# A change to a kernel

A Trainium2 kernel in raw Bass. Each change is traced through the code before it is run; then its result is given, and at the end why.

## The inputs

From the reference program:

~~~python
D_MODEL = 1024
BATCH = 1
SEQ = 1024
DEPTH = 2
DEC_BATCH = 8
DEC_SEQ = 16
PAST_LEN = 1024
CHUNK = 64
Q_BLOCK = 128
N_EVEN = (DEPTH + 1) // 2
N_ODD = DEPTH // 2
DN_ALPHA = (2.0 * DEPTH) ** 0.25
DN_BETA = (8.0 * DEPTH) ** -0.25
LN_EPS = 1e-5
NORM_EPS = 1e-6
ROPE_THETA = 500000.0
MLA_HEADS = 8
MLA_Q_LORA = 256
MLA_KV_LORA = 256
MLA_NOPE = 64
MLA_ROPE = 32
MLA_V = 64
MLA_SCALE = (MLA_NOPE + MLA_ROPE) ** -0.5
RET_HEADS = 8
RET_DK = 64
RET_DV = 64
RET_THETA = 10000.0
GLA_HEADS = 4
GLA_DK = 64
GLA_DV = 128
GLA_LOW_RANK = 16
GLA_GATE_NORM = 16.0
SWA_HEADS = 8
SWA_KV_HEADS = 2
SWA_GROUP = SWA_HEADS // SWA_KV_HEADS
SWA_HD = 64
WINDOW = 128
WINDOW_CHUNKS = WINDOW // CHUNK
SWA_ROT = SWA_HD // 4
SWA_SCALE = SWA_HD ** -0.5
D_FF = 2816
CONV_W = 3
EVEN_SIZES = (MLA_Q_LORA, MLA_KV_LORA, MLA_ROPE, RET_HEADS * RET_DK, RET_HEADS * RET_DK, RET_HEADS * RET_DV, RET_HEADS * RET_DV)
IN_EVEN = sum(EVEN_SIZES)
IN_ODD = sum(ODD_SIZES)
~~~

The reference program's inputs, by name, type and shape:

~~~text
x_prompt: float32 [1, 1024, 1024]
x_sample: float32 [8, 16, 1024]
cache_mla_ckv: float32 [1, 8, 1024, 256]
cache_mla_kpe: float32 [1, 8, 1024, 32]
state_ret: float32 [1, 8, 8, 64, 64]
state_gla: float32 [1, 8, 4, 64, 128]
cache_swa_k: float32 [1, 8, 128, 2, 64]
cache_swa_v: float32 [1, 8, 128, 2, 64]
state_ffn_conv: float32 [2, 8, 2, 5632]
w_in_even: float32 [1, 1024, 2592]
mla_q_norm: float32 [1, 256]
mla_w_uq: float32 [1, 256, 768]
mla_kv_norm: float32 [1, 256]
mla_w_ukv: float32 [1, 256, 1024]
ret_norm: float32 [1, 512]
w_out_even: float32 [1, 1024, 1024]
w_in_odd: float32 [1, 1024, 2320]
gla_w_a2: float32 [1, 16, 256]
gla_b_a: float32 [1, 256]
gla_norm: float32 [1, 512]
swa_sinks: float32 [1, 8]
w_out_odd: float32 [1, 1024, 1024]
ffn_w_up: float32 [2, 1024, 5632]
ffn_conv_w: float32 [2, 3, 5632]
ffn_conv_b: float32 [2, 5632]
ffn_w_down: float32 [2, 2816, 1024]
ln_mix_g: float32 [2, 1024]
ln_mix_b: float32 [2, 1024]
ln_ffn_g: float32 [2, 1024]
ln_ffn_b: float32 [2, 1024]
~~~

## The kernel

This version passes the check below. Parts that the changes do not touch are left out, as marked.

~~~python
from contextlib import contextmanager
import numpy as np
import concourse.bass as bass
from concourse import mybir
F = mybir.dt.float32
R = mybir.dt.float32r
ACT = mybir.ActivationFunctionType
ALU = mybir.AluOpType
AX = mybir.AxisListType
P = 128
D = 1024
KD = D // P
SEQ = 1024
TP = SEQ // P
NT = TP + 1
TOK = NT * P
# ... lines 17 to 33 left out
        self.eng, self.sem, self.done, self.n, self.i, self.per = eng, sem, 0, 0, None, 0
# ... lines 35 to 40 left out
        self.done, self.n, self.per = self.done + self.n, 0, per
# ... lines 42 to 45 left out
        self.done, self.n, self.i = self.done + count * per, 0, None
class Ctx:
    def __init__(self, nc, A):
        self.nc, self.A = nc, A
# ... lines 50 to 55 left out
        return self.nc.alloc_sbuf_tensor_at(name, shape, R, offset=self.places[of])
    def sem(self, name):
        return self.nc.alloc_semaphore(name=name)
# ... lines 59 to 71 left out
        self.w_hi = c.sem(name + "_hi_done")
        self.w_split = [c.sem(f"{name}_split_{e}") for e in ("pool", "dve")]
    def load(self, sp, i=0, ks=None):
# ... lines 75 to 89 left out
    def wait(self, pe, k, i=0):
# ... lines 91 to 100 left out
        last = mm3(c.nc, out, (c.xTh[:, k, xs], c.xTl[:, k, xs]), (w.hi[:, k, cols], w.lo[:, k, cols]),
                   k == 0, k == KD - 1)
    return last
def phase_latents(c, M):
    nc, A, PS = c.nc, c.A, c.PS
# ... lines 106 to 114 left out
    (xh, wh, xlo, wlp, wlv, prj, ev, tr, tev, kp, kr, rs_in, rs_out, nd, ld, outs, dch, ach, kept) = (c.sem("lat_" + n) for n in names)
# ... lines 116 to 288 left out
def phase_mla_prompt(c, M):
    nc, A, PS = c.nc, c.A, c.PS
# ... lines 291 to 293 left out
    wq, wk, wl = M.wq, M.wk, M.wl
# ... lines 295 to 300 left out
    (wvl, rl, wtl, prj, pa, pd, kcp, sc, nms, ex, inv, scl, tr, ptd, pta, pv, ow, dch) = (c.sem("mla_" + s) for s in names)
# ... lines 302 to 320 left out
    def keys(r, x, a):
        K, first = (M.KT, TOK) if x == 0 else (KTb, SEQ)
# ... lines 323 to 333 left out
    with nc.Block() as block:
# ... lines 335 to 365 left out
        def _(pe):
# ... lines 367 to 389 left out
            def scores(u):
# ... lines 391 to 397 left out
                for a in range(0, n, 512):
                    K, first = keys(r, x, a)
# ... lines 400 to 441 left out
        def _(act):
            def piece(j):
# ... lines 444 to 447 left out
                elif kind == "k":
                    for y in range(2):
                        K, first = keys(r, y, g)
# ... lines 451 to 534 left out
    nc, A, PS = c.nc, c.A, c.PS
# ... lines 536 to 558 left out
    (ol_, vl0, vl1, qd, sc, nms, ex, tr, pt, pv, orr, otr, otd, uv, dch) = (c.sem("ms_" + s) for s in names)
    rcd = c.sem("ms_reciprocal")
    names = ("cache_hi", "cache_split", "kpe_hi", "kpe_split", "q_hi", "q_split", "own_mask")
    (chi, csp, khi, ksp, qhi, qsp, om) = (c.sem("ms_" + s) for s in names)
# ... lines 563 to 766 left out
        self.c, self.layer, self.base, self.size = c, layer, base, 99008
# ... lines 768 to 772 left out
    def at(self, name, offset, shape, dt=F):
        assert offset % 32 == 0 and offset + 4 * int(np.prod(shape[1:])) <= self.size, name
        return self.c.nc.alloc_sbuf_tensor_at(name, shape, dt, offset=self.base + offset)
# ... lines 776 to 787 left out
def phase_linear(c, block, ret, X, G):
    nc, A, PS = c.nc, c.A, c.PS
# ... lines 790 to 823 left out
    SN = c.sb(tag + "_s1", [DK, NB, P])
# ... lines 825 to 828 left out
    (cl, cu, qkr, vgr, tr, qkT, sc, ptr, kv, sr, pv, orr, sti, sto, td, vmr, s0l, outs, s1r, dch, ach, qz, s0u, scr, out1) = (c.sem(f"{tag}_{s}") for s in names)
# ... lines 830 to 836 left out
    if True:
# ... lines 838 to 1039 left out
        def _(dve):
# ... lines 1041 to 1064 left out
            def mask_and_state(n):
# ... lines 1066 to 1084 left out
                else:
# ... lines 1086 to 1094 left out
                    if ret:
                        full, g = SN[:].rearrange("p b v -> p (b v)"), rG[:, i, 1:2]
# ... lines 1097 to 1169 left out
def phase_swa(c, G):
    nc, A, PS = c.nc, c.A, c.PS
# ... lines 1172 to 1175 left out
    KT = c.sb("swa_kT", [P, TOK])
# ... lines 1177 to 1192 left out
    (cl, ckl, cvl, prj, cu, qkr, vr, tr, qkT, sc, nms, ex, ptt, ptd, pta, pv, ow, ko, outs, ost, dch, cpy, on) = (c.sem("swa_" + s) for s in names)
# ... lines 1194 to 1219 left out
    with nc.Block() as block:
# ... lines 1221 to 1279 left out
        def _(pe):
# ... lines 1281 to 1381 left out
            def sums(b):
                bank, tiles = SUMS[b]
                if b == 0:
                    pe.wait_ge(gt, 1)
                    pe.wait_ge(qkr, TILES)
                    pe.wait_ge(vr, TILES)
                if b == 1:
                    pe.wait_ge(qkT, TILES)
                    pe.wait_ge(qkl, 2 * TP)
                if b >= 2:
                    pe.wait_ge(suk, b - 1)
                for x, t in enumerate(tiles):
                    o = c.at["TRIS"] if t == TP else c.at["MID"]
                    last = nc.tensor.matmul(PS[:, bank, 256 * x:256 * x + 256], c.masks[:, o:o + P], G.eN[:, t, :], start=True, stop=True,
                                            skip_group_check=True)
                last.then_inc(su, 1)
# ... lines 1398 to 1545 left out
        def _(dve):
# ... lines 1547 to 1567 left out
            def halves_lo(n):
# ... lines 1569 to 1574 left out
                nc.vector.tensor_tensor(K1[HD:P, t, :], PS[0:64, 2, 2 * P:3 * P], K1[0:HD, t, :].bitcast(F), ALU.subtract).then_inc(qkl, 1)
# ... lines 1576 to 1582 left out
            def attend(m):
# ... lines 1584 to 1594 left out
                nc.vector.tensor_tensor(es[:, m % 2, r], s, nm[:, m % 2, r], ALU.add).then_inc(nms, 1)
# ... lines 1596 to 1627 left out
            dve.wait_ge(cl, 112)
            link(nc.vector.tensor_scalar(nsk[:], sk[:], -1.0, None, ALU.mult))
            for s in range(SLOTS):
# ... lines 1631 to 1641 left out
                if s == 15:
                    dve.wait_ge(ln, 1)
                    dve.wait_ge(lgk, NT)
                    nc.vector.scalar_tensor_tensor(G.eN[:].rearrange("p t n -> p (t n)"), G.eN[:].rearrange("p t n -> p (t n)"), 0.0,
                                                   G.eB[:].rearrange("p t n -> p (t n)"), ALU.min, ALU.subtract).then_inc(gt, 1)
# ... lines 1647 to 1653 left out
            for k in range(1, KD, 2):
                dve.wait_ge(G.w.w_hi, k + 1)
                nc.vector.tensor_tensor(G.w.lo[:, k, :], G.w.raw[:, k % 4, :], G.w.hi[:, k, :].bitcast(F), ALU.subtract).then_inc(G.w.w_split[1], 1)
class Norm:
    def __init__(self, c, tag, gain, bias):
# ... lines 1659 to 1665 left out
        self.ep, self.var, self.std, self.rs, self.nd, self.gd, self.xr = (c.sem(tag + s) for s in names)
    def set_eps(self, dve):
        self.nc.vector.memset(self.eps[:], LN_EPS).then_inc(self.ep, 1)
    def stats(self, dve, link, t):
# ... lines 1670 to 1674 left out
        dve.sem_inc(self.var, 1)
# ... lines 1676 to 1684 left out
    def rstd(self, dve, link, t):
# ... lines 1686 to 1689 left out
        dve.sem_inc(self.rs, 1)
# ... lines 1691 to 1693 left out
    def finish(self, dve, link, t, done):
# ... lines 1695 to 1697 left out
        self.nc.vector.scalar_tensor_tensor(x, x, mv, self.bias, ALU.mult, ALU.add).then_inc(done, 1)
# ... lines 1699 to 1706 left out
    def add_bias(self, eng, ops, t, done=None):
        eng.wait_ge(self.gd, t + 1)
        x = self.c.XM[:, t, :]
        ops.tensor_tensor(x, x, self.bias, ALU.add).then_inc(done or self.xr, 1)
def phase_trunk(c, block, layer, m, L):
    nc, A, PS = c.nc, c.A, c.PS
    tag = f"tk{layer}_"
    more = layer == 0
    AS_IS = 4 if layer == 0 else 0
    xTh, xTl, XM = c.xTh, c.xTl, c.XM
# ... lines 1717 to 1723 left out
    t1 = m.at(tag + "t1", 32768, [P, 4, 576])
# ... lines 1725 to 1727 left out
    T4 = m.at(tag + "t4", 60416, [P, 2, 4, 576], R)
    s1 = m.at(tag + "s1", 78848, [P, 2, 320])
    wraw = m.at(tag + "wraw", 81920, [P, 2, D])
    Sw = m.at(tag + "sums", 90112, [P, 4, 512])
    mx8 = m.at(tag + "mixT_last", 90112, [P, 2, KD, P], R)
    cw = m.at(tag + "cw", 98304, [P, 2, NJ * 4])
# ... lines 1734 to 1742 stand in the diff
    graw = (m.at(tag + "graw0", 83456, [P, TOK]), m.at(tag + "graw1", 78848, [P, TOK]))
    draw = (m.at(tag + "draw0", 88064, [P, D]), m.at(tag + "draw1", 92160, [P, D]))
    rest = nc.alloc_sbuf_tensor_at(tag + "resid", [P, NT, D], F, offset=c.places["xT_hi"])
    fg = m.at(tag + "ffn_gain", 9216, [P, D])
    fb = m.at(tag + "ffn_bias", 88064, [P, D])
    mnorm = Norm(c, tag + "m_", mgb[:, 0, :], mgb[:, 1, :])
    fnorm = Norm(c, tag + "f_", fg[:], fb[:])
    resid = A["x_in"] if layer == 0 else A["x1"]
    dst = A["x1"] if layer == 0 else A["o_y"]
    flat = lambda a, b: PS[:, a:b, :].rearrange("p b n -> p (b n)")
    names = ("gb_loaded", "x_used", "mix_transposed", "mixT_hi", "mixT_ready", "last_half", "projected",
             "x_transposed", "xT_hi", "xT_ready", "x_kept", "dve")
    (gl_, xu, mt, mh, ml, lh, om, xt, xh, xlo, xk, dch) = (c.sem(tag + s) for s in names)
    asis = c.sem(tag + "mix_as_is")
# ... lines 1757 to 1765 stand in the diff
    (d0l, d1l, g0l, g1l, dgh, dlp, dlv, rl, dm, ad, ra, outs, fch, fgl, fxt, fxh, fxlo, ys, fodd) = (c.sem(tag + s) for s in names)
    lab = (la, lb)
    LAST = NJ - 1
# ... lines 1769 to 1784 left out
    def ge(eng, sem, v):
        if not isinstance(v, int) or v > 0:
            eng.wait_ge(sem, v)
    def pick(ap, j):
        return ap[j] if isinstance(j, int) else one(ap, j)
    def cols(j, a, n):
        return slice(j * a, j * a + n) if isinstance(j, int) else bass.ds(j * a, n)
    def col4(j, n):
        return slice(4 * j + n, 4 * j + n + 1) if isinstance(j, int) else bass.ds(4 * j + n, 1)
    def tile(t):
        return slice(t * P, (t + 1) * P)
# ... lines 1796 to 1798 left out
    def placed(x, ks, t):
        if t < TP:
            return x[:, ks, PLACE[t]:PLACE[t] + P]
        return x[:, ks, :].rearrange("p k (g n) -> p k g n", g=2)[:, :, :, 512:576]
    def mixT(part, ks, t):
        return (xTh, xTl)[part][:, ks, PLACE[t]:PLACE[t] + P] if t < TP else mx8[:, part, ks]
    def from_k(ap, t):
        return by_k(ap) if t < TP else ap.rearrange("p (k g n) -> p k g n", g=2, n=64)
# ... lines 1807 to 1809 left out
    sample_u = lambda ab, g: u[:, ab, US:].rearrange("p (b t) -> p b t", b=NB)[:, 4 * g:4 * g + 4, 2:]
    as_prompt = lambda ap: ap[:, 0:256].rearrange("p (s n) -> p s n", s=2)
    as_sample = lambda ap: ap[:, 256:320].rearrange("p (b t) -> p b t", b=4)
# ... lines 1813 to 1818 stand in the diff
    A11, A12, S2, S3, A22, S1, S4 = range(7)
    PRODUCTS = ((A11, X11), (A12, X21), (S2, T2x), (S3, T3x), (A22, T4x), (S1, T1x), (S4, X22))
    FREED = (-8, -7, -6, -4, -2, -1, 0, None, None, 1, 2, 3, 4, 5)
    if True:
        @block.sync
        def _(sp):
            def raw(j, order=(0, 1)):
                for ab in order:
                    sp.dma_start(wraw[:, ab, :], pick(A["w_up"][layer, :, ab], j)).then_inc(lab[ab], 16)
            def keep_x(t):
                sp.wait_ge(mnorm.xr, t + 1)
                sp.dma_start(A["x_mid"][layer][t], XM[:, t, :]).then_inc(xk, 16)
            def store_g(j):
                sp.wait_ge(gr, j + 1)
                sp.dma_start(pick(A["g_mid"][layer], j), gf[:]).then_inc(gst, 16)
            def next_raw(w):
                sp.wait_ge(wl, 7 * (w - STD) + 5)
                sp.wait_ge(sd, 4 * (w - STD) + 4)
# ... lines 1837 to 1840 left out
            sp.wait_ge(L.outs, 64 * (2 if layer == 0 else 1))
            sp.wait_ge(L.out1, 64 * (2 if layer == 0 else 1))
            raw(0, (1, 0))
            for t in range(NT):
                if t < 2:
                    sp.wait_ge(mws[t], 3)
                else:
                    sp.wait_ge(xu, t - 1)
                sp.dma_start(xin[:, t % 2, :], resid[t]).then_inc(xl[t % 2], 16)
                if t == 1:
# ... lines 1851 to 1863 stand in the diff
            sp.wait_ge(us, 4)
            raw(2)
# ... lines 1866 to 1871 left out
            def load_pair(p):
# ... lines 1873 to 1875 left out
                for i, (dl, gl) in enumerate(((d0l, g0l), (d1l, g1l))):
                    sp.dma_start(draw[i][:], A["w_down"][layer, 2 * p + i]).then_inc(dl, 16)
                    sp.dma_start(graw[i][:], A["g_mid"][layer][2 * p + i]).then_inc(gl, 16)
            sp.wait_ge(wl, 7 * (LAST - STD + 1))
            sp.wait_ge(gst, 32)
            sp.dma_start(draw[0][:], A["w_down"][layer, 0]).then_inc(d0l, 16)
            sp.dma_start(draw[1][:], A["w_down"][layer, 1]).then_inc(d1l, 16)
            sp.dma_start(graw[0][:], A["g_mid"][layer][0]).then_inc(g0l, 16)
            store_g(LAST - 1)
            sp.wait_ge(ev, 14 * (LAST - STD) + 4)
            sp.dma_start(graw[1][:], A["g_mid"][layer][1]).then_inc(g1l, 16)
            load_pair(1)
            store_g(LAST)
            sp.wait_ge(gst, 16 * NJ)
            sp.wait_ge(sk, 2 * NJ)
            sp.dma_start(A["o_conv"][layer], new[:]).then_inc(outs, 16)
            sp.wait_ge(pr, 14 * (LAST - STD + 1))
            sp.wait_ge(xk, 16 * NT)
            for t in range(NT):
                sp.dma_start(rest[:, t, :], A["x_mid"][layer][t]).then_inc(rl, 16)
            sp.dma_start(fg[:], A["ln_ffn_g"][layer].partition_broadcast(P)).then_inc(fgl, 16)
            for p in range(2, PAIRS):
                load_pair(p)
            sp.wait_ge(dlp, 2 * PAIRS)
            sp.dma_start(fb[:], A["ln_ffn_b"][layer].partition_broadcast(P)).then_inc(fgl, 16)
            for t in range(NT):
                sp.wait_ge(*normed(t))
                sp.dma_start(dst[t], XM[:, t, :]).then_inc(ys, 16)
# ... lines 1904 to 1906 left out
        def _(pool):
            for k in range(0, KD, 2):
                m.make_lo(pool, nc.gpsimd, k, m.mwp)
            def split_up(j, ab):
                pool.wait_ge(uh, 2 * j + 2 - ab)
                out = W7[:, 2 - 2 * ab:4 - 2 * ab]
                nc.gpsimd.tensor_tensor(out[:, :, 1], wraw[:, ab, :].rearrange("p (s n) -> p s n", s=2), out[:, :, 0].bitcast(F), ALU.subtract).then_inc(us, 1)
# ... lines 1914 to 1918 left out
            def keep_state(j, ab):
                if isinstance(j, int) and j < STD:
                    pool.wait_ge(ur, (6, 8)[1 - ab] if j == 0 else (12, 16)[1 - ab])
                else:
                    pool.wait_ge(ev, 14 * (j - STD) + 14 - 3 * ab)
# ... lines 1924 to 1927 left out
            def w_lo(j, i):
                pool.wait_ge(wh, 7 * (j - STD) + i + 1)
                src = {A11: wraw[:, 0, 0:512], A12: wraw[:, 0, 512:D], A22: wraw[:, 1, 512:D]}.get(i)
# ... lines 1931 to 1938 stand in the diff
            split_up(0, 1)
            split_up(0, 0)
# ... lines 1941 to 1950 stand in the diff
            keep_state(0, 1)
            split_up(1, 0)
            keep_state(0, 0)
            halos(1)
            for i in (A11, A12):
                w_lo(2, i)
            keep_state(1, 1)
            keep_state(1, 0)
            for i in (S2, S3):
                w_lo(2, i)
            halos(2)
            for i in (A22, S1, S4):
                w_lo(2, i)
            for i in (A11, A12):
                w_lo(3, i)
            keep_state(2, 1)
            for i in (S2, S3, A22, S1, S4):
                w_lo(3, i)
# ... lines 1969 to 1978 left out
            def split_pair(p):
                pool.wait_ge(dgh, 4 * p + 1)
                nc.gpsimd.tensor_tensor(dAB[p % 2][:, 0, 1], draw[0][:], dAB[p % 2][:, 0, 0].bitcast(F), ALU.subtract).then_inc(dlp, 1)
                pool.wait_ge(dgh, 4 * p + 3)
                nc.gpsimd.tensor_tensor(gAB[p % 2][0][:, 1], graw[0][:], gAB[p % 2][0][:, 0].bitcast(F), ALU.subtract).then_inc(dlp, 1)
# ... lines 1984 to 1995 left out
        def _(pe):
            def mix_t(t):
                pe.wait_ge(L.td, L.norms - 1 if t < 5 else L.norms)
                if t:
                    pe.wait_ge(ml, t)
                for k in range(AS_IS, KD):
                    last = nc.tensor.transpose(PS[:, k // 4, (k % 4) * P:(k % 4 + 1) * P], XM[:, t, k * P:(k + 1) * P], c.ident[:])
# ... lines 2003 to 2012 stand in the diff
                    pe.wait_ge(mws[k % 2], k // 2 + 1)
                return mm3(nc, PS[:, 2 + 2 * (t % 2) + half, :], (mixT(0, k, t), mixT(1, k, t)), (m.w[:, k, 0, half, :], m.w[:, k, 1, half, :]),
# ... lines 2015 to 2019 left out
            def up_part(ab, g, bank):
                n, at = WIDTH[g // 2], 576 * (g % 2) + AT[g // 2]
                for k in range(KD):
                    s, ks = 2 - 2 * ab + k // 4, slice(k % 4 * P, k % 4 * P + P)
                    last = mm3(nc, PS[:, bank, 0:n], (W7[:, s, 0, ks], W7[:, s, 1, ks]), (xTh[:, k, at:at + n], xTl[:, k, at:at + n]),
                               k == 0, k == KD - 1)
                last.then_inc(um, 1)
            def products(j, first=False):
                jj = j - STD
                for i, (s, x) in enumerate(PRODUCTS):
                    pe.wait_ge(wl, 7 * jj + s + 1)
                    if first and 2 <= i <= 5:
                        pe.wait_ge(tl, max(i - 1, 2))
                    for p in range(2):
                        q = 2 * i + p
                        if q in (7, 8):
                            pe.wait_ge(ea, 2 * jj + q - 6)
                        elif q < 7 and first:
                            pe.wait_ge(ur, min(13 + q, 16))
                        else:
                            pe.wait_ge(ev, 14 * jj + FREED[q])
                        n, at = WIDTH[p], AT[p]
                        for k in range(4):
                            ks = slice(k * P, k * P + P)
                            last = mm3(nc, PS[:, q % 7, 0:n], (W7[:, s, 0, ks], W7[:, s, 1, ks]), (x[0][:, k, at:at + n], x[1][:, k, at:at + n]),
                                       k == 0, k == 3)
                        last.then_inc(pr, 1)
# ... lines 2047 to 2052 left out
            def down(p, q):
                have_pair(p)
                for n in range(HALVES):
                    ge(pe, ad, HALVES * p + n - 5)
                    if isinstance(p, int) and p == 0 and n < 6:
                        pe.wait_ge(ev, 14 * (LAST - STD + 1) + FREED[n])
# ... lines 2059 to 2070 left out
            def tail_down(t, q, first):
                for half in range(2):
                    for i in range(2):
                        end = half_down(PS[:, 2 * tail_pair(t) + half, :], q, i, t, half, first and i == 0, not first and i == 1)
# ... lines 2075 to 2079 left out
            for t in range(NT):
                pe.wait_ge(ml, t + 1)
                if t >= 2:
                    pe.wait_ge(xu, t - 1)
# ... lines 2084 to 2089 left out
                mix(t, 1).then_inc(om, 1)
                if t == 2:
                    pe.wait_ge(L.s1r, 4)
                if t >= 2:
                    x_t(t - 2)
            for k in range(KD):
                if k == 2:
                    last.then_inc(lh, 1)
                for half in range(2):
                    last = mix_part(t, half, k)
            last.then_inc(om, 1)
            x_t(NT - 3)
            for p, (ab, g) in enumerate(ORDER0):
                if g == 0:
                    pe.wait_ge(us, 2 - ab)
                if p in (2, 3):
                    pe.wait_ge(ur, p - 1)
                if p == 4:
                    pe.wait_ge(xu, NT)
                    pe.wait_ge(xlo, NT)
# ... lines 2110 to 2117 stand in the diff
                pe.wait_ge(ur, (3, 4, 7, 8, 9, 10, 11, 12)[p])
                up_part(ab, g, BANK1[p])
            products(2, True)
# ... lines 2121 to 2144 left out
        def _(act):
            def mix_hi(t):
                if t:
                    act.wait_ge(mt, t + 1)
                if AS_IS:
                    last = nc.scalar.activation(mixT(0, slice(0, AS_IS), t), by_k(XM[:, t, 0:AS_IS * P]), ACT.Copy)
                    if t == 0:
                        last.then_inc(asis, 1)
                if t == 0:
                    act.wait_ge(mt, 1)
# ... lines 2155 to 2161 stand in the diff
                nc.scalar.activation(W7[:, 2 - 2 * ab:4 - 2 * ab, 0], wraw[:, ab, :].rearrange("p (s n) -> p s n", s=2), ACT.Copy).then_inc(uh, 1)
            def take(j, p):
                ab, g = (ORDER0, ORDER1)[j][p]
                bank = (BANK0, BANK1)[j][p]
                act.wait_ge(um, 8 * j + p + 1)
# ... lines 2167 to 2169 left out
                to_u(ab, g // 2, g % 2, lambda out, view: nc.scalar.activation(out, view(PS[:, bank, :]), ACT.Copy)).then_inc(ur, 1)
            def w_hi(j, i):
                jj = j - STD
                src = {A11: wraw[:, 0, 0:512], A12: wraw[:, 0, 512:D], A22: wraw[:, 1, 512:D]}.get(i)
                if src is None:
                    n = (S1, S2, S3, S4).index(i)
                    act.wait_ge(sd, 4 * jj + n + 1)
                    src = Sw[:, n, :]
                elif i == A11:
                    act.wait_ge(la, 16 * j + 16)
                elif i == A22:
                    act.wait_ge(lb, 16 * j + 16)
                if isinstance(j, int) and j == STD:
                    act.wait_ge(um, 12 if i in (A11, A12) else 16)
                    if i >= 4:
                        act.wait_ge(tl, 4)
                else:
                    act.wait_ge(pr, 14 * jj - 14 + 2 * i + 2)
                nc.scalar.activation(W7[:, i, 0], src, ACT.Copy).then_inc(wh, 1)
            def centre_tap(j, ab):
                if isinstance(j, int) and j < STD:
                    act.wait_ge(ur, (6, 8)[1 - ab] if j == 0 else (12, 16)[1 - ab])
                else:
                    act.wait_ge(ev, 14 * (j - STD) + 14 - 3 * ab)
# ... lines 2194 to 2198 left out
                nc.scalar.activation(cv[:, 0, 2:], cv[:, 0, 2:], ACT.Silu).then_inc(si, 1)
            def keep_s1(j, p):
                act.wait_ge(pr, 14 * (j - STD) + p + 1)
# ... lines 2202 to 2210 stand in the diff
                if isinstance(p, int) and p == 0:
                    act.wait_ge(pr, 14 * (LAST - STD) + (10 if g else 8))
                elif isinstance(p, int) and p == 1:
# ... lines 2214 to 2220 left out
            def dg_pair(p, q, ns=range(4)):
                for n in ns:
                    i, g = dg_hi(p, n)
                    if g:
                        nc.scalar.activation(gAB[q][i][:, 0], graw[i][:], ACT.Copy).then_inc(dgh, 1)
                    else:
                        nc.scalar.activation(dAB[q][:, i, 0], draw[i][:], ACT.Copy).then_inc(dgh, 1)
# ... lines 2228 to 2236 left out
            m.make_hi(act, 7)
            for t in range(NT):
                if t + 1 < NT:
# ... lines 2240 to 2245 stand in the diff
                    hi_up(0, 0, 0)
# ... lines 2247 to 2256 stand in the diff
            act.wait_ge(cl, 32)
            centre_tap(0, 1)
            centre_tap(0, 0)
# ... lines 2260 to 2270 stand in the diff
            for p in range(4, 8):
# ... lines 2272 to 2277 stand in the diff
            act.wait_ge(um, 16)
            nc.scalar.activation(T1x[0], t1[:], ACT.Copy).then_inc(th, 1)
            silu(1)
            for i in (A22, S1, S4):
                w_hi(2, i)
            w_hi(3, A11)
            w_hi(3, A12)
            centre_tap(2, 1)
            for i in (S2, S3, A22, S1, S4):
                w_hi(3, i)
# ... lines 2288 to 2292 left out
            with act.Fori(0, LOOP) as r:
                j = r + 3
                window(j)
                for i in range(5):
                    w_hi(j + 1, i)
                centre_tap(j, 1)
                for i in (5, 6):
# ... lines 2300 to 2308 stand in the diff
            with act.Fori(0, (PAIRS - 3) // 2) as r:
                dg_pair(2 * r + 2, 0)
                dg_pair(2 * r + 3, 1)
            dg_pair(PAIRS - 1, 0)
            fnorm.early_root(act)
            def f_hi(t):
                act.wait_ge(fxt, t + 1)
                nc.scalar.activation(xTh[:, :, tile(t)], by_k(flat(f_banks(t), f_banks(t) + 2)), ACT.Copy).then_inc(fxh, 1)
# ... lines 2317 to 2326 left out
        def _(dve):
            link = Chain(dve, dch)
            mnorm.set_eps(dve)
            fnorm.set_eps(dve)
            def mix_lo(t):
                if t:
                    dve.wait_ge(mh, t + 1)
                elif AS_IS:
                    dve.wait_ge(asis, 1)
                if AS_IS:
                    nc.vector.tensor_tensor(mixT(1, slice(0, AS_IS), t), by_k(XM[:, t, 0:AS_IS * P]),
                                            mixT(0, slice(0, AS_IS), t).bitcast(F), ALU.subtract)
                if t == 0:
                    dve.wait_ge(mh, 1)
                nc.vector.tensor_tensor(mixT(1, slice(AS_IS, KD), t), by_k(flat(AS_IS // 4, 2)),
# ... lines 2342 to 2348 stand in the diff
            m.make_lo(dve, nc.vector, 3, m.mwv)
            L.norm_late(1)
            m.make_lo(dve, nc.vector, 5, m.mwv)
            m.make_lo(dve, nc.vector, 7, m.mwv)
            for t in range(NT):
# ... lines 2354 to 2359 left out
                dve.wait_ge(om, t + 1)
                dve.wait_ge(xl[t % 2], 16 * (t // 2 + 1))
                link(nc.vector.scalar_tensor_tensor(XM[:, t, :], xin[:, t % 2, :], ALPHA, flat(2 + 2 * (t % 2), 4 + 2 * (t % 2)), ALU.mult, ALU.add))
                dve.sem_inc(xu, 1)
                mnorm.stats(dve, link, t)
                mnorm.rstd(dve, link, t)
            x_lo(NT - 3)
            x_lo(NT - 2)
# ... lines 2368 to 2389 stand in the diff
                    dve.wait_ge(c0, i)
                    nc.vector.scalar_tensor_tensor(cv[:, ab, 2:], u[:, ab, 1:UW - 1], cw[:, ab, col4(j, 1)], cv[:, ab, 2:], ALU.mult, ALU.add).then_inc(cch, 1)
                else:
                    dve.wait_ge(cch, i)
                    nc.vector.scalar_tensor_tensor(cv[:, ab, 2:], u[:, ab, 0:UW - 2], cw[:, ab, col4(j, 0)], cv[:, ab, 2:], ALU.mult, ALU.add).then_inc(cvd, 1)
# ... lines 2395 to 2399 left out
                new_a, new_b = (cv[:, ab, US:].rearrange("p (b t) -> p b t", b=NB)[:, :, 2:] for ab in range(2))
                nc.vector.tensor_tensor(gf[:, SEQ:].rearrange("p (b t) -> p b t", b=NB), new_a, new_b, ALU.mult).then_inc(gr, 1)
# ... lines 2402 to 2407 stand in the diff
                if n == 0:
                    dve.wait_ge(la, 16 * j + 16)
                    dve.wait_ge(lb, 16 * j + 16)
                    ge(dve, wl, 7 * jj)
                if n in (1, 3):
                    dve.wait_ge(sd, 4 * jj + n)
                x, y, op = ((a21, a22, ALU.add), (Sw[:, 0, :], a11, ALU.subtract), (a11, a21, ALU.subtract), (a12, Sw[:, 1, :], ALU.subtract))[n]
                nc.vector.tensor_tensor(Sw[:, n, :], x, y, op).then_inc(sd, 1)
            def plus(i, p, out, view, x):
                return nc.vector.tensor_tensor(out, x, view(PS[:, (2 * i + p) % 7, :]), ALU.add)
            def take_11(j, p):
                jj = j - STD
                dve.wait_ge(pr, 14 * jj + 3 + p)
                dve.wait_ge(ea, 2 * jj + 1 + p)
                dve.wait_ge(sk, 2 * j)
                to_u(0, p, 0, lambda out, view: plus(1, p, out, view, view(s1[:, p, :]))).then_inc(ev, 1)
            def take_u2(j, p):
                dve.wait_ge(pr, 14 * (j - STD) + 5 + p)
                to_u(0, p, 1, lambda out, view: plus(2, p, out, view, view(s1[:, p, :]))).then_inc(ev, 1)
            def take_u3(j, p):
                jj = j - STD
                dve.wait_ge(pr, 14 * jj + 7 + p)
                dve.wait_ge(ev, 14 * jj + 3 + p)
# ... lines 2431 to 2433 left out
                last.then_inc(ev, 1)
            def take_21(j, p):
                jj = j - STD
                dve.wait_ge(pr, 14 * jj + 9 + p)
                dve.wait_ge(ev, 14 * jj + 5 + p)
# ... lines 2439 to 2441 left out
                last.then_inc(ev, 1)
            def take_22(j, p):
                dve.wait_ge(pr, 14 * (j - STD) + 11 + p)
                to_u(1, p, 1, lambda out, view: plus(5, p, out, view, out)).then_inc(ev, 1)
            def take_u4(j, p):
                to_u(0, p, 1, lambda out, view: plus(5, p, out, view, out)).then_inc(ev, 1)
            def take_12(j, p):
                jj = j - STD
                dve.wait_ge(pr, 14 * jj + 13 + p)
                dve.wait_ge(ev, 14 * jj + 10 + 2 * p)
                to_u(0, p, 1, lambda out, view: plus(6, p, out, view, out)).then_inc(ev, 1)
# ... lines 2453 to 2480 left out
                gate(j)
            for ab in (1, 0):
# ... lines 2483 to 2490 stand in the diff
                conv(1, ab, 1)
                conv(1, ab, 0)
            gate(1)
            t_lo(3, T1x, t1[:])
# ... lines 2495 to 2503 left out
            def d_lo(p, q):
                dve.wait_ge(dgh, 4 * p + 2)
                nc.vector.tensor_tensor(dAB[q][:, 1, 1], draw[1][:], f32(dAB[q][:, 1, 0]), ALU.subtract).then_inc(dlv, 1)
            def g_lo(p, q):
                dve.wait_ge(dgh, 4 * p + 4)
                nc.vector.tensor_tensor(gAB[q][1][:, 1], graw[1][:], f32(gAB[q][1][:, 0]), ALU.subtract).then_inc(dlv, 1)
            def add(p, n, first=False):
                dve.wait_ge(dm, HALVES * p + n + 1)
                x = XM[:, n // 2, n % 2 * 512:n % 2 * 512 + 512]
                if first:
                    nc.vector.tensor_copy(x, PS[:, n % 6, :]).then_inc(ad, 1)
                else:
                    nc.vector.tensor_tensor(x, x, PS[:, n % 6, :], ALU.add).then_inc(ad, 1)
            def add_rest(p, t):
                dve.wait_ge(ad, HALVES * p + 2 * t + 2)
                nc.vector.scalar_tensor_tensor(XM[:, t, :], rest[:, t, :], ALPHA, XM[:, t, :], ALU.mult, ALU.add).then_inc(ra, 1)
            def pair(p, q):
                for n in range(HALVES):
                    add(p, n, isinstance(p, int) and p == 0)
                    if isinstance(p, int) and p == 1 and n % 2:
# ... lines 2524 to 2540 stand in the diff
            gate(LAST)
            pair(0, 0)
# ... lines 2543 to 2549 left out
            g_lo(PAIRS - 1, 0)
            def tail_add(t):
                dve.wait_ge(dm, ADDED + t + 1)
                b = 2 * tail_pair(t)
                nc.vector.tensor_tensor(XM[:, t, :], XM[:, t, :], flat(b, b + 2), ALU.add).then_inc(ad, 1)
            def f_lo(t):
                dve.wait_ge(fxh, t + 1)
                nc.vector.tensor_tensor(xTl[:, :, tile(t)], by_k(flat(f_banks(t), f_banks(t) + 2)), f32(xTh[:, :, tile(t)]), ALU.subtract).then_inc(fxlo, 1)
# ... lines 2558 to 2579 left out
def build(nc, A, mask_columns, stages=99):
    c = Ctx(nc, A)
    c.at = mask_columns
    c.xTh = c.sb("xT_hi", [P, KD, TOK], R)
    c.xTl = c.sb("xT_lo", [P, KD, TOK], R)
    c.XM = c.sb("x_or_mix", [P, NT, D])
    c.ident = c.sb("ident", [P, P])
    c.PS = nc.alloc_psum_tensor("psum", [P, 8, 512], F)
# ... lines 2588 to 2594 left out
    W.prj, W.raw = c.sem("ret_projected"), 6
    with nc.cleanup_on_exit():
        M = Bag()
# ... lines 2598 to 2603 left out
        M.wl = c.sem("mla_w_loaded")
        M.kl = [c.sem(f"cacheT_loaded{b}") for b in range(2)]
# ... lines 2606 to 2619 left out
    with nc.cleanup_on_exit():
# ... lines 2621 to 2628 left out
        G.prj = c.sem("gla_projected")
# ... lines 2630 to 2637 left out
def constants():
# ... lines 2639 to 2652 left out
    for group, members in groups.items():
        rows = max(m[n].shape[0] for n in members)
        parts, at = [], 0
        for n in members:
            full = np.zeros((rows, m[n].shape[1]), np.float32)
# ... lines 2658 to 2762 left out
def returned(o):
# ... lines 2764 to 2773 left out
    kp, ks, vp, vs = kv
# ... lines 2775 to 2779 left out
def kernel(**inputs):
# ... lines 2781 to 2785 left out
    A = {n[3:]: nc.dram_tensor(n, a.shape, mybir.dt.from_np(a.dtype), kind="ExternalInput").ap() for n, a in arrays.items()}
    for n, shape in OUTPUTS.items():
        A[n] = nc.dram_tensor(n, shape, F, kind="ExternalOutput").ap()
    A["x1"] = nc.dram_tensor("x_between_layers", (NT, P, D), F, kind="Internal").ap()
    A["g_mid"] = nc.dram_tensor("gates_between_projections", (2, NJ, P, TOK), F, kind="Internal").ap()
    A["x_mid"] = nc.dram_tensor("x_between_sublayers", (2, NT, P, D), F, kind="Internal").ap()
# ... lines 2792 to 2794 left out
~~~

## The check

Each version is built for the chip and then run in the instruction-level simulator with its race detector on. The run must end, and the outputs must be finite and agree with the reference within bounds. A version can fail by a data race, a semaphore race, a deadlock, NaN or inf, wrong values, a read of memory that it has not written, or a refusal by the build. The simulator fills memory that was never written with NaN and refuses most reads of bytes that still belong to an earlier tile. The race detector takes semaphore waits and drains, with what follows from them, as order. Queue order serves between TensorE's matmuls and transposes, except in the row-tile case below; on another engine it does not order a compute instruction's write after an earlier compute instruction's read, whatever the distance. It also counts as data races, when nothing orders them, two engines on one PSUM bank and 32-partition quadrant, reads included; two matmuls from different row tiles of one tiling mode into one bank and quadrant; and two Pool instructions in which different Q7 cores both read or both write the same 16 partitions, the cores being counted from each operand's start partition. A wait on an engine's compute instruction covers its earlier compute instructions. Most reads of SBUF or PSUM bytes last written under another tensor's name are refused, padding included.

## Change 1, to the kernel above

~~~diff
--- before.py
+++ after.py
@@ -1734,9 +1734,9 @@
     over = c.places["x_or_mix"]
     T2 = nc.alloc_sbuf_tensor_at(tag + "t2", [P, 2, 4, 576], R, offset=over)
     T3 = nc.alloc_sbuf_tensor_at(tag + "t3", [P, 2, 4, 576], R, offset=over + 18432)
-    T2f = nc.alloc_sbuf_tensor_at(tag + "t2_sum", [P, 2, 4, 576], F, offset=over)
-    T3f = nc.alloc_sbuf_tensor_at(tag + "t3_sum", [P, 2, 4, 576], F, offset=over + 18432)
-    T4f = m.at(tag + "t4_sum", 60416, [P, 2, 4, 576])
+    t2 = (m.at(tag + "t2_front", 90112, [P, 3, 576]), m.at(tag + "t2_end", 78848, [P, 1, 576]))
+    t3 = m.at(tag + "t3_sum", 60416, [P, 4, 576])
+    t4 = m.at(tag + "t4_sum", 69632, [P, 4, 576])
     dAB = (m.at(tag + "d_even", 16384, [P, 2, 2, D], R), m.at(tag + "d_odd", 32768, [P, 2, 2, D], R))
     gAB = ((m.at(tag + "g_even0", 60416, [P, 2, TOK], R), m.at(tag + "g_even1", 69632, [P, 2, TOK], R)),
            (m.at(tag + "g_odd0", 0, [P, 2, TOK], R), m.at(tag + "g_odd1", 49152, [P, 2, TOK], R)))
@@ -1757,9 +1757,9 @@
     xl = [c.sem(f"{tag}x_loaded{s}") for s in range(2)]
     mws = (m.mwp, m.mwv)
     names = ("consts", "a_loaded", "b_loaded", "up_hi", "up_split", "up_done", "u_taken",
-             "x_joined", "t_ready", "t_hi", "t_lo", "t_dve", "w_sums", "w_hi", "w_lo", "product", "act_taken", "dve_taken",
+             "xT_kept", "t_ready", "t_hi", "t_lo", "t_dve", "w_sums", "w_hi", "w_lo", "product", "act_taken", "dve_taken",
              "c0_ready", "conv_done", "halo_ready", "state_kept", "silu_done", "g_ready", "g_stored", "conv_link")
-    (cl, la, lb, uh, us, um, ur, xj, tq, th, tl, tch, sd, wh, wl, pr, ea, ev,
+    (cl, la, lb, uh, us, um, ur, xf, tq, th, tl, tch, sd, wh, wl, pr, ea, ev,
      c0, cvd, hl, sk, si, gr, gst, cch) = (c.sem(tag + s) for s in names)
     names = ("d0_loaded", "d1_loaded", "g0_loaded", "g1_loaded", "dg_hi", "lo_pool", "lo_dve", "rest_loaded", "down_done", "added", "rest_added",
              "stored", "fdve", "fgb_loaded", "fx_transposed", "fxT_hi", "fxT_ready", "y_stored", "odd_normed")
@@ -1813,6 +1813,15 @@
     def to_u(ab, p, g, op):
         last = op(prompt_u(ab, p, g), as_prompt)
         return op(sample_u(ab, g), as_sample) if p else last
+    x_banks = lambda t: 4 if t == NT - 2 else 6
+    SUMMED = slice(0, 3), slice(3, 4)
+    def whole(g, kh, ks=slice(0, 4)):
+        x = XM[:, 0:TP, :].rearrange("p (t g) n -> p t g n", g=2)[:, :, g, 512 * kh:512 * kh + 512]
+        return x.rearrange("p t (k n) -> p t k n", n=P)[:, :, ks]
+    def ends(g, kh, ks=slice(0, 4)):
+        return XM[:, TP, 512 * kh:512 * kh + 512].rearrange("p (k g n) -> p k g n", g=2, n=64)[:, ks, g]
+    def in_tiles(ap):
+        return ap[:, :, 0:512].rearrange("p k (t n) -> p t k n", n=P)
     X11, X12, X21, X22 = ([x[:, 4 * kh:4 * kh + 4, 576 * g:576 * g + 576] for x in (xTh, xTl)] for kh, g in ((0, 0), (0, 1), (1, 0), (1, 1)))
     T1x = X12
     T2x, T3x, T4x = ([x[:, hl_] for hl_ in range(2)] for x in (T2, T3, T4))
@@ -1851,13 +1860,13 @@
                     for half, n in enumerate(("ln_mix_g", "ln_mix_b")):
                         sp.wait_ge(mws[half], 4)
                         sp.dma_start(mgb[:, half, :], A[n][layer].partition_broadcast(P)).then_inc(gl_, 16)
-                if t >= 4:
-                    keep_x(t - 4)
+                if t >= 2:
+                    keep_x(t - 2)
+            keep_x(NT - 2)
             sp.wait_ge(om, NT)
             sp.dma_start(old[:], A["conv_old"][layer]).then_inc(cl, 16)
             sp.dma_start(cw[:], A["conv_w"][layer]).then_inc(cl, 16)
-            for t in range(NT - 4, NT):
-                keep_x(t)
+            keep_x(NT - 1)
             for ab in (1, 0):
                 sp.wait_ge(us, 2 - ab)
                 raw(1, (ab,))
@@ -1931,8 +1940,6 @@
                 if src is None:
                     src = Sw[:, (S1, S2, S3, S4).index(i), :]
                 nc.gpsimd.tensor_tensor(W7[:, i, 1], src, W7[:, i, 0].bitcast(F), ALU.subtract).then_inc(wl, 1)
-            def join(x, out):
-                nc.gpsimd.tensor_tensor(out, x[0].bitcast(F), x[1].bitcast(F), ALU.add).then_inc(xj, 1)
             pool.wait_ge(gl_, 32)
             for t in range(NT - 1):
                 mnorm.scale(pool, t)
@@ -1941,10 +1948,6 @@
             mnorm.scale(pool, NT - 1)
             pool.wait_ge(om, NT)
             nc.gpsimd.memset(u[:, :, 0:2], 0.0)
-            pool.wait_ge(xlo, NT)
-            join(X12, T4f[:, 1])
-            pool.wait_ge(xk, 16 * NT)
-            join(X11, T3f[:, 0])
             pool.wait_ge(cl, 32)
             halos(0)
             split_up(1, 1)
@@ -2003,10 +2006,14 @@
                 last.then_inc(mt, 1)
             def x_t(t):
                 pe.wait_ge(mnorm.xr, t + 1)
-                if t:
-                    pe.wait_ge(xlo, t)
+                if t == NT - 2:
+                    pe.wait_ge(xu, NT - 1)
+                elif t:
+                    done = t - 1 if t == NT - 1 else t
+                    pe.wait_ge(xlo, done)
+                    pe.wait_ge(xf, done)
                 for k in range(KD):
-                    last = nc.tensor.transpose(PS[:, 6 + k // 4, (k % 4) * P:(k % 4 + 1) * P], XM[:, t, k * P:(k + 1) * P], c.ident[:])
+                    last = nc.tensor.transpose(PS[:, x_banks(t) + k // 4, (k % 4) * P:(k % 4 + 1) * P], XM[:, t, k * P:(k + 1) * P], c.ident[:])
                 last.then_inc(xt, 1)
             def mix_part(t, half, k):
                 if t == 0:
@@ -2110,8 +2117,8 @@
                 if p >= 6:
                     pe.wait_ge(ur, p - 1)
                 up_part(ab, g, BANK0[p])
-                if p < 2:
-                    x_t(NT - 2 + p)
+                if p in (0, 2):
+                    x_t(NT - 2 + p // 2)
             for p, (ab, g) in enumerate(ORDER1):
                 if g == 0:
                     pe.wait_ge(us, 4 - ab)
@@ -2155,7 +2162,12 @@
                 nc.scalar.activation(mixT(0, slice(AS_IS, KD), t), by_k(flat(AS_IS // 4, 2)), ACT.Copy).then_inc(mh, 1)
             def x_hi(t):
                 act.wait_ge(xt, t + 1)
-                nc.scalar.activation(placed(xTh, slice(0, KD), t), from_k(flat(6, 8), t), ACT.Copy).then_inc(xh, 1)
+                b = x_banks(t)
+                nc.scalar.activation(placed(xTh, slice(0, KD), t), from_k(flat(b, b + 2), t), ACT.Copy).then_inc(xh, 1)
+            def x_keep(t):
+                act.wait_ge(xk, 16 * t + 16)
+                b = x_banks(t)
+                nc.scalar.activation(XM[:, t, :], flat(b, b + 2), ACT.Copy).then_inc(xf, 1)
             def hi_up(j, ab, done):
                 act.wait_ge(lab[ab], 16 * j + 16)
                 ge(act, um, done)
@@ -2202,9 +2214,15 @@
                 if not isinstance(j, int) or j > STD:
                     act.wait_ge(ev, 14 * (j - STD) - 11 + p)
                 nc.scalar.activation(s1[:, p, 0:WIDTH[p]], PS[:, p, 0:WIDTH[p]], ACT.Copy).then_inc(ea, 1)
-            def t_hi(n, x, full):
-                act.wait_ge(tq, n + 1)
-                nc.scalar.activation(x[0], full[:, 1], ACT.Copy).then_inc(th, 1)
+            def t3_hi():
+                act.wait_ge(tq, 4)
+                nc.scalar.activation(T3x[0], t3[:], ACT.Copy).then_inc(th, 1)
+            def t2_hi():
+                nc.scalar.activation(T2x[0][:, 0:3], t2[0][:], ACT.Copy)
+                nc.scalar.activation(T2x[0][:, 3:4], t2[1][:], ACT.Copy).then_inc(th, 1)
+            def t4_hi():
+                act.wait_ge(tl, 1)
+                nc.scalar.activation(T4x[0], t4[:], ACT.Copy).then_inc(th, 1)
             def dg_hi(p, n):
                 i, g = n % 2, n // 2
                 act.wait_ge(((d0l, d1l), (g0l, g1l))[g][i], 16 * p + 16)
@@ -2240,6 +2258,7 @@
                     mix_hi(t + 1)
                 if t >= 3:
                     x_hi(t - 3)
+                    x_keep(t - 3)
                 if t == NT - 1:
                     act.wait_ge(lh, 1)
                     hi_up(0, 1, 0)
@@ -2247,10 +2266,15 @@
                 mnorm.root(act, t)
                 mnorm.normalise(act, t)
             x_hi(NT - 3)
+            x_keep(NT - 3)
             for p in range(8):
                 take(0, p)
-                if p < 2:
-                    x_hi(NT - 2 + p)
+                if p == 0:
+                    x_hi(NT - 2)
+                    x_keep(NT - 2)
+                if p == 2:
+                    x_hi(NT - 1)
+                    x_keep(NT - 1)
                 if p == 5:
                     hi_up(1, 1, 6)
             hi_up(1, 0, 8)
@@ -2260,11 +2284,11 @@
             take(1, 0)
             take(1, 1)
             silu(0)
-            t_hi(0, T3x, T3f)
+            t3_hi()
             take(1, 2)
-            t_hi(1, T2x, T2f)
+            t2_hi()
             take(1, 3)
-            t_hi(2, T4x, T4f)
+            t4_hi()
             w_hi(2, A11)
             w_hi(2, A12)
             centre_tap(1, 1)
@@ -2272,6 +2296,7 @@
                 take(1, p)
             centre_tap(1, 0)
             w_hi(2, S2)
+            act.wait_ge(tl, 2)
             keep_s1(2, 0)
             w_hi(2, S3)
             keep_s1(2, 1)
@@ -2300,9 +2325,8 @@
                     w_hi(j + 1, i)
                 centre_tap(j, 0)
             window(LAST)
-            dg_pair(0, 0, (0, 1, 2))
+            dg_pair(0, 0)
             centre_tap(LAST, 1)
-            dg_pair(0, 0, (3,))
             centre_tap(LAST, 0)
             silu(LAST)
             dg_pair(1, 1)
@@ -2342,7 +2366,8 @@
                                         mixT(0, slice(AS_IS, KD), t).bitcast(F), ALU.subtract).then_inc(ml, 1)
             def x_lo(t):
                 dve.wait_ge(xh, t + 1)
-                nc.vector.tensor_tensor(placed(xTl, slice(0, KD), t), from_k(flat(6, 8), t), placed(xTh, slice(0, KD), t).bitcast(F), ALU.subtract).then_inc(xlo, 1)
+                b = x_banks(t)
+                nc.vector.tensor_tensor(placed(xTl, slice(0, KD), t), from_k(flat(b, b + 2), t), placed(xTh, slice(0, KD), t).bitcast(F), ALU.subtract).then_inc(xlo, 1)
             mix_lo(0)
             m.make_lo(dve, nc.vector, 1, m.mwv)
             L.norm_late(0)
@@ -2368,22 +2393,28 @@
             mnorm.add_bias(dve, nc.vector, NT - 1)
             x_lo(NT - 1)
             tlink = Chain(dve, tch)
-            def sums(out, a, b, op, done=None):
-                tlink(nc.vector.tensor_tensor(out, a, b, op))
-                if done is not None:
-                    dve.sem_inc(done, 1)
             f32 = lambda ap: ap.bitcast(F)
-            x12, x11, x22, x21 = T4f[:, 1], T3f[:, 0], T2f[:, 0], T4f[:, 0]
-            dve.wait_ge(xlo, NT)
-            dve.wait_ge(xk, 16 * NT)
-            sums(x22, f32(X22[0]), f32(X22[1]), ALU.add)
-            dve.wait_ge(xj, 1)
-            sums(T3f[:, 1], x22, x12, ALU.subtract)
-            dve.wait_ge(xj, 2)
-            sums(t1[:], x12, x11, ALU.subtract, tq)
-            sums(T2f[:, 1], x22, t1[:], ALU.subtract, tq)
-            sums(x21, f32(X21[0]), f32(X21[1]), ALU.add)
-            sums(T4f[:, 1], x21, T2f[:, 1], ALU.subtract, tq)
+            def sums(out, a, b, ks=slice(0, 4)):
+                at = slice(0, ks.stop - ks.start)
+                main = nc.vector.tensor_tensor(in_tiles(out[:, at]), a(0, ks), b(0, ks), ALU.subtract)
+                tlink(main)
+                tlink(nc.vector.tensor_tensor(out[:, at, 512:576], a(1, ks), b(1, ks), ALU.subtract))
+            def of_x(g, kh):
+                return lambda end, ks: (ends if end else whole)(g, kh, ks)
+            def of_sum(ap, first=0):
+                return lambda end, ks: ap[:, ks.start - first:ks.stop - first, 512:576] if end else in_tiles(ap[:, ks.start - first:ks.stop - first])
+            x11, x12, x21, x22 = (of_x(g, kh) for kh, g in ((0, 0), (0, 1), (1, 0), (1, 1)))
+            dve.wait_ge(xf, NT)
+            sums(t1, x12, x11)
+            dve.sem_inc(tq, 1)
+            sums(t3, x22, x12)
+            dve.sem_inc(tq, 1)
+            for part, ks in zip(t2, SUMMED):
+                sums(part, x22, of_sum(t1), ks)
+            dve.sem_inc(tq, 1)
+            for part, ks in zip(t2, SUMMED):
+                sums(t4[:, ks], of_sum(part, ks.start), x21, ks)
+            dve.sem_inc(tq, 1)
             def conv(j, ab, tap):
                 i = 2 * j + 2 - ab
                 if tap:
@@ -2402,6 +2433,10 @@
             def t_lo(n, x, full):
                 dve.wait_ge(th, n + 1)
                 nc.vector.tensor_tensor(x[1], full, f32(x[0]), ALU.subtract).then_inc(tl, 1)
+            def t2_lo():
+                dve.wait_ge(th, 2)
+                nc.vector.tensor_tensor(T2x[1][:, 0:3], t2[0][:], f32(T2x[0][:, 0:3]), ALU.subtract)
+                nc.vector.tensor_tensor(T2x[1][:, 3:4], t2[1][:], f32(T2x[0][:, 3:4]), ALU.subtract).then_inc(tl, 1)
             def w_sum(j, n):
                 jj = j - STD
                 a11, a12, a21, a22 = (wraw[:, ab, h * 512:h * 512 + 512] for ab in range(2) for h in range(2))
@@ -2483,8 +2518,10 @@
                 conv(0, ab, 1)
                 conv(0, ab, 0)
             gate(0)
-            for n, (x, full) in enumerate(((T3x, T3f), (T2x, T2f), (T4x, T4f))):
-                t_lo(n, x, full[:, 1])
+            t_lo(0, T3x, t3[:])
+            t2_lo()
+            t_lo(2, T4x, t4[:])
+            dve.wait_ge(tl, 2)
             for n in range(4):
                 w_sum(2, n)
             for ab in (1, 0):
@@ -2524,17 +2561,17 @@
                         if n == 1:
                             dve.wait_ge(rl, 16 * NT)
                         add_rest(p, n // 2)
-                    if n == 9:
+                    if n == (7 if isinstance(p, int) and p == 1 else 9):
                         d_lo(p + 1, 1 - q)
-                    if n == 13:
+                    if n == (9 if isinstance(p, int) and p == 1 else 13):
                         g_lo(p + 1, 1 - q)
             window(LAST, False)
             d_lo(0, 0)
             take_p5(LAST)
+            g_lo(0, 0)
             take_12(LAST, 0)
             conv(LAST, 1, 1)
             take_12(LAST, 1)
-            g_lo(0, 0)
             conv(LAST, 1, 0)
             conv(LAST, 0, 1)
             conv(LAST, 0, 0)
~~~

### Trace

1. Inventory, in diff order.
- Buffers: T2f, T3f, T4f go. New are t2 (90112 `[P,3,576]` and 78848 `[P,1,576]`), t3 (60416) and t4 (69632).
- Semaphores: `xj` becomes `xf`.
- Helpers: `x_banks`, `whole`, `ends`, `in_tiles`; `whole` and `ends` view XM by group.
- SP: `keep_x(t - 2)` replaces `keep_x(t - 4)`, with later copies moved.
- Pool: both joins go, with the waits on `xlo` and `xk`.
- PE: `x_t` waits on `xlo` and `xf`; tile 7 goes to banks 4 and 5, called after up parts 0 and 2.
- ACT: new `x_keep` reads PSUM and writes XM; t3/t2/t4 hi; a `tl` wait before `keep_s1`; `dg_pair(0, 0)` unsplit.
- DVE: `x_lo` by `x_banks`; sums from XM; `t2_lo`; a `tl` wait before `w_sum`; d/g lo moved.

2. Space of the sums. t3 is 4·576·4 = 9216 bytes, 60416 to 69632; t4 runs 69632 to 78848. T4 covers 60416 to 78848, so T4x[0] lies over t3 and T4x[1] over t4. t2 front is 6912 bytes, 90112 to 97024, over Sw and mx8; its end is 2304 bytes, 78848 to 81152, over s1. All stay below 99008.

3. Is t3 overwritten too early? `t4_hi` waits `tl` ≥ 1, which `t_lo(0, ...)` gives after `th` ≥ 1, so both readers of t3 are complete. `t_lo(2, ...)` writes T4x[1] over t4, its own input at equal positions, after `th` ≥ 3, when `t4_hi` has read it. That closes.

4. Is t2 overwritten too early? `dve.wait_ge(tl, 2)` stands before `w_sum(2, n)` writes Sw, and `act.wait_ge(tl, 2)` before `keep_s1` writes s1. `tl` = 2 comes from the second `t2_lo` instruction, and a wait on it covers the first. `t2_hi` finished earlier by `th` ≥ 2. t2 is first written after `xf` ≥ NT, long after `lh`/`om`-side uses of mx8: `x_t(8)` needs `xr` 9, which follows `om` 9. Closed.

5. Are the XM bytes free for T2 and T3? T2 fills bytes 0 to 18431 of XM, T3 the next 18432, in all 36864 = 9·1024·4. `t3_hi` waits `tq` ≥ 4, after every linked sum that reads XM. `t2_hi` has no wait of its own but follows `t3_hi` on ACT, and `tq` = 4 already covers t2 and its readers. This holds.

6. Signs: t1 = x12 − x11, t3 = x22 − x12, t2 = x22 − t1, t4 = t2 − x21. The old T4 sum was `x21 - T2`. The new one has the opposite sign. The matching consumer is `take_12`, adding product 6 (S4, X22), and `take_21` in left-out lines, using product 4 (A22, T4x). `take_21`'s body is left out and unchanged, so its sign is not printed. The old lines call `sums(T4f[:, 1], x21, T2f[:, 1], ALU.subtract, tq)`, that is x21 − t2; the new call is `sums(t4[:, ks], of_sum(part, ks.start), x21, ks)`, that is t2 − x21.

7. A correction to the reading of step 6: an unchanged consumer would receive −T4 in place of T4. Whether take_21 adds or subtracts, the same line cannot serve both signs, unless the operation is insensitive to it, which a product is not. Is the old sign certain? `sums(out, a, b, op)` called `tensor_tensor(out, a, b, op)`, with a = x21 and b = T2. So the value's sign really flips, and the printed diff alters neither the product nor its weights. This points to wrong values, if the run reaches its comparison.

8. PSUM in `x_keep`. For tile 0, b = 6. ACT runs `x_hi(0)` with `.then_inc(xh, 1)`, then `x_keep(0)`: `act.wait_ge(xk, 16 * t + 16)` and `activation(XM[:, t, :], flat(b, b + 2), ACT.Copy)`, reading banks 6 and 7 over all partitions. DVE runs `x_lo(0)`: `dve.wait_ge(xh, t + 1)` and a subtract whose first input is `flat(b, b + 2)`, banks 6 and 7 too. Does anything order the two? `x_lo` waits only on `xh`, given before `x_keep`. `x_keep` waits only on `xk`, a DMA count that depends on `xr`, not on `xlo`.

9. Could neighbours order them? The loop placement of `x_lo` is partly left out, so the printed tail is taken. After its loop DVE runs `x_lo(6)`, waiting `xh` ≥ 7. ACT runs `x_hi(6)`, then at once `x_keep(6)`, waiting `xk` ≥ 112. `keep_x(6)` needs `xr` ≥ 7, from DVE. No `xlo` value appears on that path, and DVE does not wait on `xf` before `x_lo(6)`. Tile 8 is alike: `x_hi(8)`, `x_keep(8)` against `x_lo(8)`, with DVE's `xf` ≥ NT wait coming only after it. The Trainium skill's PSUM page says that two engines on one bank and quadrant at once collide, ScalarE read with VectorE read included.

10. PE reuse of the banks. `x_t(1)` waits `xlo` ≥ 1 and `xf` ≥ 1; `x_t(8)` waits 7 and 7 for banks 6 and 7. Tile 7 in banks 4 and 5 waits `xu` ≥ 8, when mix(7) is taken. PE against both readers closes; only reader against reader stays open.

11. The `xk` wait. `x_keep(0)` waits 16 while `keep_x(1)`, needing only `xr` ≥ 2, may be in flight on the same semaphore. ACT normalises tiles 1 and 2 before `x_keep(0)`, so nothing holds that copy back. By the skill's DMA page, increments of the later copy can fill the count before the first has landed. Then `x_keep` overwrites XM while `keep_x(0)` reads it. This is a second open place.

12. The lo moves: `g_lo(0, 0)` needs `dgh` ≥ 4, now given before `centre_tap(LAST, 1)`. `dg_hi(p, n=3)` has a PE wait of `pr` 10, which does not depend on the later DVE steps as far as printed.

13. Ranking. The ACT/DVE read pair on banks 6 and 7 is unordered from the first tiles in layer 0, before the sums are formed. The shared `xk` count is met in the same stretch. The sign question would show only at the final comparison, and its consumer is left out. A data race, a PSUM bank conflict between `x_keep` and `x_lo`, is expected first.

Verdict before the run: it fails with a data race (chance of passing: 4 in 100).

### Result

The version failed with a semaphore race.

~~~text
SemaphoreRace: Activation (I-10627) waits for semaphore $166 tk0_x_kept >= 16, which can be met by SP (I-7397) (incremented it to 16) and also by SP (I-7401) (incremented it to 32): on hardware the wait may pass after either.
~~~

## Trying a fix

Step 11 found it: `tk0_x_kept` is `xk`, and SP's increments to 16 and 32 are `keep_x(0)` and `keep_x(1)`. SP must await earlier copies. Also mended: step 8's unordered bank readers, by an `xlo` wait, and steps 6 and 7's sign, by restoring x21 − t2.

~~~diff
--- before.py
+++ after.py
@@ -1837,4 +1837,5 @@
             def keep_x(t):
                 sp.wait_ge(mnorm.xr, t + 1)
+                ge(sp, xk, 16 * t)
                 sp.dma_start(A["x_mid"][layer][t], XM[:, t, :]).then_inc(xk, 16)
             def store_g(j):
@@ -2167,4 +2168,5 @@
             def x_keep(t):
                 act.wait_ge(xk, 16 * t + 16)
+                act.wait_ge(xlo, t + 1)
                 b = x_banks(t)
                 nc.scalar.activation(XM[:, t, :], flat(b, b + 2), ACT.Copy).then_inc(xf, 1)
@@ -2414,5 +2416,5 @@
             dve.sem_inc(tq, 1)
             for part, ks in zip(t2, SUMMED):
-                sums(t4[:, ks], of_sum(part, ks.start), x21, ks)
+                sums(t4[:, ks], x21, of_sum(part, ks.start), ks)
             dve.sem_inc(tq, 1)
             def conv(j, ab, tap):
~~~

Each later copy's increments now follow the sixteen that `x_keep` counts. `x_keep(t)` follows `x_lo(t)`, which needs only `xh`, given just before, and likely stands ahead of `stats` in the DVE loop, so no cycle should form. The unchanged consumer again receives the old sign. Left-out bank tables, `PLACE` and the moved d/g lo steps remain the risks, a hidden race at the pair boundary above all. Chance of passing: 66 in 100.

The patched version passed the check.

The run confirms that the three edits together pass; none was tested alone, and the patched version was not run on a chip. The SP wait cures the shared count by issuing each `keep_x` copy only after the earlier ones have landed, but gives up the overlap of one `x_mid` copy with the next. A semaphore per tile would keep it. That `x_lo` stands ahead of `stats` in the DVE loop was a guess at left-out lines.

## Why change 1 failed

A wait for part of a DMA semaphore's total is sound only if a later copy's increments are ordered after that wait, or after the increments that it counts. The race report shows a wait that breaks this rule, and the DMA page of the Trainium skill gives the mechanism: engine completions of a later copy in flight can fill the count.

Before the change the same increments were safe, because every printed wait asked for the total, `16 * NT`.

The trace in hindsight. Step 11 found the cause, but step 13 ranked it below the PSUM pair. It assumed that the bank conflict comes first "from the first tiles". Inside `x_keep` the line `act.wait_ge(xk, 16 * t + 16)` stands before the `activation` that reads the banks. The ambiguous wait is therefore met before the conflicting read exists.

The unordered reads of steps 8 and 9 follow from the printed lines, though no run shows them. The patched version orders them with `act.wait_ge(xlo, t + 1)`. The flipped sign of steps 6 and 7 follows from the printed lines too. The patched version restores x21 − t2, and the wrong values were not run.

Step 6 wrongly names `take_12` as a consumer of T4: its product 6 is (S4, X22), and only product 4, (A22, T4x), reads T4. Step 12 is wrong in detail: the value that ACT awaits on `pr` in `dg_hi` is `14 * (LAST - STD) + 10` for the gates, not 10.

To carry over. When a change adds a wait for part of a DMA semaphore's total, check that every later copy's increments on that semaphore are ordered after the wait, or after the increments that it counts. When one helper has two faults, rank the wait that stands first in it above the access behind it, if the increments that can meet the wait have landed by then, as both had here.
